# A change to a kernel

A Trainium2 kernel in Tile. Each change is traced through the code before it is run; then its result is given, and at the end why.

## The inputs

From the reference program:

~~~python
D_MODEL = 1024
BATCH = 1
SEQ = 2048
DEPTH = 1
DEC_BATCH = 1
DEC_SEQ = 4096
PAST_LEN = 128
D_MIX = D_MODEL
CHUNK = 128
A_HEADS = 4
A_WIDTH = 3 * D_MIX // 8
A_HEAD_DIM = A_WIDTH // A_HEADS
POOL_WINDOWS = (2, 4, 8, 16)
B_GROUPS = len(POOL_WINDOWS)
B_WIDTH = 3 * D_MIX // 8
B_GROUP_DIM = B_WIDTH // B_GROUPS
C_GROUPS = 4
C_WIDTH = D_MIX - A_WIDTH - B_WIDTH
C_GROUP_DIM = C_WIDTH // C_GROUPS
SPLIT_WIDTHS = (A_WIDTH, A_WIDTH, A_WIDTH, B_WIDTH, B_WIDTH, C_WIDTH, C_WIDTH)
IN_WIDTH = sum(SPLIT_WIDTHS)
EPS = 1e-6
kernel_name = "hybrid_sgu_pool_fourier_encoder"
_drawn_inputs = setup_inputs
def setup_inputs(seed: int = 0) -> dict:
    key = jax.random.key(seed)
    ks = jax.random.split(key, 14)
    f32 = jnp.float32
    nrm = lambda k, shape, s: (jax.random.normal(k, shape, f32) * s)
    return {
        "x_prompt": nrm(ks[0], (BATCH, SEQ, D_MODEL), 1.0),
        "x_sample": nrm(ks[1], (DEC_BATCH, DEC_SEQ, D_MODEL), 1.0),
        "pre_norm_g": 1.0 + nrm(ks[2], (DEPTH, D_MODEL), 0.05),
        "w_in": nrm(ks[3], (DEPTH, D_MODEL, IN_WIDTH), D_MODEL ** -0.5),
        "a_ln_g": 1.0 + nrm(ks[4], (DEPTH, A_WIDTH), 0.05),
        "a_ln_b": nrm(ks[5], (DEPTH, A_WIDTH), 0.02),
        "a_w_s": nrm(ks[6], (DEPTH, A_HEADS, CHUNK, CHUNK), CHUNK ** -0.5),
        "a_b_s": 1.0 + nrm(ks[7], (DEPTH, A_HEADS, CHUNK), 0.1),
        "b_w": nrm(ks[8], (DEPTH, B_GROUPS, B_GROUP_DIM, B_GROUP_DIM), B_GROUP_DIM ** -0.5),
        "b_scale": 1.0 + nrm(ks[9], (DEPTH, B_WIDTH), 0.1),
        "c_w": nrm(ks[10], (DEPTH, C_GROUPS, C_GROUP_DIM, C_GROUP_DIM), C_GROUP_DIM ** -0.5),
        "w_out": nrm(ks[11], (DEPTH, D_MIX, D_MODEL), D_MIX ** -0.5),
        "post_norm_g": 1.0 + nrm(ks[12], (DEPTH, D_MODEL), 0.05),
    }
def setup_inputs(seed=0):
    import zlib
    import numpy as np
    out = dict(_drawn_inputs(seed))
    spreads = {}
    factors = {'a_ln_g': 3.569, 'a_ln_b': 7.547}
    for name, (base, spread) in spreads.items():
        noise = np.random.default_rng([zlib.crc32(name.encode()), seed]).standard_normal(out[name].shape)
        drawn = base * np.exp(spread * noise) if base else spread * noise
        out[name] = __import__('jax').numpy.asarray(drawn.astype(out[name].dtype))
    for name, factor in factors.items():
        out[name] = (out[name] * factor).astype(out[name].dtype)
    return out
~~~

## The kernel

This version passes the check below. Parts that the changes do not touch are left out, as marked.

~~~python
import math
from contextlib import ExitStack
import numpy as np
import concourse.bass as bass
import concourse.tile as tile
from concourse import mybir
from concourse._compat import with_exitstack
F32 = mybir.dt.float32
F32R = mybir.dt.float32r
AF = mybir.ActivationFunctionType
ALU = mybir.AluOpType
P = 128
D = 1024
NK = D // P
TB = 512
NCH = TB // P
HB = TB // 2
SB = 2 * TB
SEQS = (4096, 2048)
# ... lines 20 to 24 left out
POOL_ORDER = np.concatenate([np.arange(256), np.arange(288, 384), np.arange(256, 288)])
# ... lines 26 to 59 left out
):
# ... lines 61 to 71 left out
    w0g, wpa, e0, rpool, e1 = pool("w0g", 2), pool("wpa", 12), pool("e0", 1), pool("rpool", 1), pool("e0b", 1)
# ... lines 73 to 75 left out
        return psum.tile(list(shape), F32, tag="ps", name=name)
# ... lines 77 to 107 left out
    def split(src, hi, lo, pool_lo=False):
        last_cast[0] = nc.scalar.copy(hi, src)
        return (nc.gpsimd if pool_lo else nc.vector).tensor_sub(lo, src, hi.bitcast(F32))
    def mm3(ps, lh, ll, rh, rl, first, last):
        nc.tensor.matmul(ps, lh, rh, start=first, stop=False, skip_group_check=True)
        nc.tensor.matmul(ps, lh, rl, start=False, stop=False, skip_group_check=True)
        last_product[0] = nc.tensor.matmul(ps, ll, rh, start=False, stop=last, skip_group_check=True)
    ORDER = ("P1", "P2", "X1", "X2", "Y1", "X3", "Y2")
# ... lines 116 to 122 stand in the diff
        eng.tensor_sub(b22, b22, b11)
        eng.tensor_sub(b21, b21, b22)
    def operands(quads, s1, make, order, sum_engines, prepare=None, store=None):
        a11, a12, a21, a22 = quads
        e = sum_engines
        src = {"P1": a11, "P2": a12, "X1": a11, "X2": a21, "Y1": s1, "X3": a22, "Y2": a12}
        for m in order:
            if m == "P1":
                if prepare:
                    prepare(0)
                op = make(a11, m)
# ... lines 134 to 139 left out
                if store:
                    store("Y1", s1)
                yield op
                continue
            elif m == "X1" and order[0] == "P1":
                e[1].tensor_sub(a11, s1, a11)
                if store:
                    store("X1", a11)
            elif m == "X2":
                e[2].tensor_sub(a21, a22, a11)
                if store:
                    store("X2", a21)
            elif m == "Y1":
                e[3].tensor_sub(a12, a12, a11)
                if store:
                    store("Y2", a12)
            yield make(src[m], m)
    last_split = [None]
    def make_operand(name, pool_lo=()):
        def make(src, m):
            hi = hpool.tile([P, 4, HB], F32R, tag="h", name=f"{name}_{m}h")
            lo = hpool.tile([P, 4, HB], F32R, tag="h", name=f"{name}_{m}l")
            last_split[0] = split(src.rearrange("p (k t) -> p k t", k=4), hi, lo, m in pool_lo)
            return hi, lo
        return make
    class Pair:
        def __init__(self, w, name, sb_pool, bufs=3):
# ... lines 167 to 197 left out
    def run_wide(pairs, m, op, c11, c12, c21, c22, f11=None, f21=None, s1=None):
        f21, s1 = f21 or nc.scalar.copy, s1 or c11
        pss = [pr.product(m, op) for pr in pairs]
        for t, ps in enumerate(pss):
# ... lines 202 to 217 left out
    fpool = mpool = mtpool = None
    def ftile(name, shape, dt=F32):
        return fpool.tile(list(shape), dt, tag="f", name=name, bufs=7)
    o_d, zz_d = [], []
    for s, S in enumerate(SEQS):
        o_d.append({})
        zz_d.append({S: z_d[s]})
        L = S
# ... lines 226 to 249 left out
    def square_piece(b, xs, a, i, eng):
# ... lines 251 to 253 left out
        src = xs[2 * a + i // 2][:, (i % 2) * 2 * HB : (i % 2 + 1) * 2 * HB]
# ... lines 255 to 265 left out
        ps = bank(f"pss{name}", (P, NCH))[:, :n]
# ... lines 267 to 270 left out
    def rstd_rows(name, ps, more=None):
# ... lines 272 to 280 left out
    def row_squares(b):
        ss = e0.tile([P, 2 * NCH], F32, tag="ss8", name=f"ss8_{b}", bufs=2)
        for c in range(NCH):
# ... lines 284 to 286 left out
            for h in range(2):
                half = t[:, h * TB : (h + 1) * TB]
# ... lines 289 to 294 left out
        ps = bank(f"prb{b}")
# ... lines 296 to 305 left out
    def keep_operand(b):
        def store(m, t):
            nc.sync.dma_start(op_d[b, OUT_ORDER.index(m)], t)
        return store
    def normaliser(b, xs, rbc):
        def normalise(q, ks=range(4)):
            a, kh = q // 2, q % 2
            for k in ks:
                sl = slice(k * HB, (k + 1) * HB)
# ... lines 315 to 321 left out
    def row_tile(name):
        return rpool.tile([P, D], F32, tag="wrow", name=name, bufs=2)
# ... lines 324 to 362 left out
        ps = bank(f"pfc{m}").rearrange("p (k c) -> p k c", k=4)
# ... lines 364 to 373 left out
        for part in weight_parts(m, fold_fourier(m)):
# ... lines 375 to 381 left out
    def split_low(part, eng=nc.vector):
        eng.tensor_sub(part[2], part[0], part[1].bitcast(F32))
    class Chunks:
        def __init__(self, c, name):
            self.c, self.name, self.ps = c, name, {}
        def product(self, m, op):
# ... lines 388 to 393 left out
            sl = slice(self.c * P, (self.c + 1) * P)
# ... lines 395 to 399 left out
    class Block:
# ... lines 401 to 412 left out
        def steps(self, m, op):
# ... lines 414 to 423 left out
        def after(self, m):
            for u in self.units:
                ps = u.ps[m[0]]
                if m == "P1":
                    u.s1 = u.small("s1")
                    nc.scalar.copy(u.s1, ps)
# ... lines 430 to 432 left out
                elif m == "P2":
                    nc.scalar.activation(self.vf[u.c][:, 0:192], ps[:, 0:192], AF.Gelu_apprx_tanh)
                    zt = e1.tile([P, P], F32, tag="zt", name=f"zt{u.name}", bufs=2)
                    nc.scalar.copy(zt, ps[:, 192:320])
                    s, t0 = in_seq(chunk(self.b, u.c))
                    nc.sync.dma_start(z_d[s][t0 : t0 + P, 0:P], zt)
                elif m == "X2":
                    u.u3 = u.small("u3")
                    nc.vector.tensor_add(u.u3, ps, u.s1)
                elif m == "Y1":
                    nc.vector.tensor_add(u.u3, ps, u.u3)
                    self.finish(u.u3, u.c + 2, 1)
                elif m == "X3":
# ... lines 446 to 452 left out
            lo_, hi_ = slice(0, HB), slice(HB, TB)
            if m == "P1":
                cgp.s1 = cgp.small("s1")
                nc.scalar.copy(cgp.s1, ps)
# ... lines 457 to 459 left out
            elif m == "P2":
                nc.scalar.copy(cgts[:, 0, lo_], ps)
            elif m == "X2":
                cgp.u3 = cgp.small("u3")
                nc.vector.tensor_add(cgp.u3, ps, cgp.s1)
            elif m == "Y1":
                nc.vector.tensor_add(cgts[:, 1, hi_], ps, cgp.u3)
            elif m == "X3":
                nc.vector.tensor_add(cgts[:, 0, hi_], ps, cgp.s1)
            elif m == "Y2":
                nc.vector.tensor_add(cgts[:, 1, lo_], ps, cgp.u2)
# ... lines 471 to 477 stand in the diff
        if low:
            nc.vector.tensor_sub(hl[1][:, ks], x, hl[0][:, ks].bitcast(F32))
        else:
            nc.scalar.copy(hl[0][:, ks], x)
# ... lines 482 to 490 left out
    def rest_of_weights(i):
        split_weights(("X2", "Y2", "Y1", "X3")[i])
        if i in (1, 2):
            for quads, eng in ((wv, nc.gpsimd), (cwq, nc.vector), (wcg, nc.gpsimd)):
                weight_sum(quads, i + 1, eng)
    k01, k23 = slice(0, 2), slice(2, 4)
    nblk = Block(0)
    V, G, A = nc.vector, nc.gpsimd, nc.scalar
    with tc.manual_schedule(engines={E.PE, E.DVE, E.Activation, E.Pool}):
# ... lines 500 to 502 left out
        rows = sum_rows("00", [add_rest(sqa, V)])
        rr = rstd_rows("00", rows)
# ... lines 505 to 528 left out
        steps = nblk.steps("P1", op1)
        next(steps)
        split_low(parts2[2], G)
        rows = sum_rows("01", [add_rest(sqb, V)])
# ... lines 533 to 546 left out
        steps = nblk.steps("P2", op2)
# ... lines 548 to 561 left out
        for ks, sl in ((k01, slice(0, TB)), (k23, slice(TB, 2 * TB))):
# ... lines 563 to 587 left out
    def fold_pool_weights(h):
# ... lines 589 to 597 left out
        for i in range(2):
# ... lines 599 to 602 left out
            nc.scalar.copy(o[:, 4 * i : 4 * i + 4], ps)
        for t, c, d, n in POOLED[h]:
            nc.sync.dma_start(wb_d[t].rearrange("p (k c) -> p k c", k=NK)[:, :, c : c + n], o[:, :, d : d + n])
        yield
    W_H0, W_H1 = slice(0, TB), slice(TB, 2 * TB)
    def place(name, m, i):
        return wall_d[name][OUT_ORDER.index(m)][:, i]
    def sum_weights(name, i, ra, rb):
# ... lines 611 to 618 left out
        for m, q in zip(("Y1", "X2", "X3", "X1"), quads):
            nc.sync.dma_start(place(name, m, i), q)
        yield
# ... lines 622 to 625 left out
    for b in range(NB):
        blk = nblk
        if b + 1 < NB:
            nxs = load_x(b + 1, xt, "p")
            nblk = Block(b + 1)
        for i, m in enumerate(ORDER):
            op = ready.pop(0)
            if b > 0 or i > 2:
                blk.product(m, op)
            if b == 0 and 0 < i < 4:
                rest_of_weights(i)
            if b > 0 or i > 1:
                blk.after(m)
            if i < 5:
                if b > 0 or i > 0:
                    ready.append(next(stream))
            elif b + 1 < NB:
# ... lines 643 to 649 stand in the diff
            if i == 0 and b + 1 < NB:
                nsq = row_squares(b + 1)
            if i == 2 and b + 1 < NB:
                nrbc = statistics(b + 1, nsq)
            if i in (1, 5):
                run_background(1)
        for c in range(NCH):
            nc.sync.dma_start(vn_d[chunk(b, c) // P], blk.vf[c])
        nc.scalar.activation(blk.cgts, blk.cgts, AF.Silu)
        for a in range(2):
            s, t0 = in_seq(chunk(b, 2 * a))
            nc.sync.dma_start(
                gc_d[s][:, t0 : t0 + HB].rearrange("(j p) t -> p j t", p=P), blk.cgts[:, :, a * HB : (a + 1) * HB]
# ... lines 663 to 669 left out
    wpool = {m: keep(f"w{m}", 2) for m in ("P1", "X1", "P2", "X2", "Y1", "X3", "Y2")}
# ... lines 671 to 673 left out
    fpool, mpool = pool("fpool", 1), pool("mpool", 1)
    last_pool = phase.enter_context(ExitStack())
    e1 = last_pool.enter_context(tc.tile_pool(name="e1", bufs=1, reuse_waits="tile"))
# ... lines 677 to 680 left out
    def load_operand(j):
        if j < len(todo):
            n, b, m = todo[j]
            lo = lp[j % 3].tile([P, 2, 4, HB], F32R, tag="l", name=f"{n}{b}_{m}l")
            for h in range(2):
                nc.sync.dma_start(
                    lo[:, h].bitcast(F32).rearrange("p k t -> p (k t)"), op_d[2 * b + h, OUT_ORDER.index(m)]
                )
            whole[j] = lo
    def cut_operand(j):
        if j < len(todo):
            n, b, m = todo[j]
# ... lines 693 to 699 stand in the diff
        lo, hi = (wpool[m].tile([P, 3, 4, P], F32R, tag="w", name=f"w{name}{m}{x}") for x in "lh")
        dst = lo.bitcast(F32).rearrange("p t k c -> p t (k c)")
        if name == "b" and m[0] == "P":
            src = wb_d[:, :, (W_H0, W_H1)[m == "P2"]].rearrange("t p c -> p t c")
        else:
            src = wall_d[name][OUT_ORDER.index(m)]
        nc.sync.dma_start(dst, src)
        raw[m] = lo, hi
# ... lines 708 to 715 stand in the diff
            self.load, self.pre, self.compute, self.store = load, pre, compute, store
    steps, at = [], [-2]
    def part(i, what):
        if 0 <= i < len(steps) and getattr(steps[i], what):
# ... lines 720 to 730 stand in the diff
    ws = mpool.tile([P, 4, P], F32, name="ws")
    ttab = mpool.tile([P, 3, P], F32, name="ttab")
    def table_steps():
        st = {}
        def load():
            nc.sync.dma_start(lng, ln_g)
            nc.sync.dma_start(lnb, ln_b)
            nc.sync.dma_start(ws, ws_t)
            st["bs"] = ftile("bs", (P, P))
            for h in range(4):
                nc.sync.dma_start(st["bs"][32 * h : 32 * h + 32], b_s[h].partition_broadcast(32))
        def compute():
            prs = wide_bank("G", "prs")[:, 0:P]
            for h in range(4):
                nc.tensor.matmul(prs[32 * h : 32 * h + 32], ones, ws[:, h], start=True, stop=True)
            rsum = ftile("rsum", (P, P))
            nc.scalar.copy(rsum, prs)
            for t in range(3):
                nc.vector.scalar_tensor_tensor(ttab[:, t], rsum, lnb[:, t : t + 1], st["bs"], ALU.mult, ALU.add)
        def load_mix():
            st["ab"] = ftile("cwa", (P, 2, P)), ftile("cwb", (P, 2, P))
            for t, src in zip(st["ab"], (cw_a, cw_b)):
                nc.sync.dma_start(t, src.rearrange("j p c -> p j c"))
        def compute_mix():
            for pair in range(2):
                a, b = (t[:, pair] for t in st["ab"])
                wf = mpool.tile([P, P], F32, name=f"cmf{pair}")
                wh = mpool.tile([P, 2, P], F32R, name=f"cmh{pair}")
                wl = mpool.tile([P, 2, P], F32R, name=f"cml{pair}")
                nc.vector.scalar_tensor_tensor(a, b, sgn, a, ALU.mult, ALU.add)
                nc.vector.tensor_scalar_mul(wf, a, sgn)
                split(wf, wh[:, 0], wl[:, 0])
                split(a, wh[:, 1], wl[:, 1])
                cmix.append((wf, wh, wl))
        return [Step(compute, load), Step(compute_mix, load_mix), Step(), Step()]
    cmix = []
    def fold_steps(s, L, r):
        R, H = L // 1024, L // 512
        src = zz_d[s][L]
        nm = f"{s}_{L}_{r}"
        cos, sin = slice(0, NCOS), slice(NCOS, P)
        flat = lambda t: t.rearrange("p a g c -> p a (g c)")
        lo, hi, ol, oh = [], [], [], []
        def load():
            for i in range(2):
                for lst, j in ((lo, r + i * R), (hi, r + i * R + H)):
                    t = ftile(f"fz{nm}{i}{j}", (P, 2, 2, P))
                    nc.sync.dma_start(flat(t), quad(src, j))
                    lst.append(t)
        def compute():
            ol.extend(ftile(f"fo{nm}{i}", (P, 2, 2, P), F32R) for i in range(2))
            o = [t.bitcast(F32) for t in ol]
            for a in range(2):
                for dst, i, ch, flip in ((0, 0, cos, 0), (1, 1, cos, 0), (0, 1, sin, 0), (1, 0, sin, 1)):
                    x, y = (hi[i], lo[i]) if flip else (lo[i], hi[i])
                    nc.vector.tensor_sub(o[dst][:, a, :, ch], x[:, a, :, ch], y[:, a, :, ch])
            for i in range(2):
                nc.vector.tensor_add(lo[i], lo[i], hi[i])
                oh.append(ftile(f"fh{nm}{i}", (P, 2, 2, P), F32R))
                split(o[i], oh[i], ol[i])
            if L == 1024:
                nc.vector.tensor_sub(hi[0], lo[0], lo[1])
                nc.vector.tensor_add(lo[0], lo[0], lo[1])
        def store():
            for i in range(2):
                for x, t in enumerate((oh[i], ol[i])):
                    for g in range(2):
                        nc.sync.dma_start(o_d[s][L][r + i * R, g][:, x], t[:, :, g].bitcast(F32))
                if L > 1024:
                    nc.sync.dma_start(quad(zz_d[s][L // 2], r + i * R), flat(lo[i]))
# ... lines 801 to 807 stand in the diff
                nc.sync.dma_start(place(name, m, i), src)
        return Step(copy)
    copies = [copy_step("a", t, w2[t][:, W_H0], w2[t][:, W_H1], w2[3 + t][:, W_H1]) for t in range(3)]
    copies += [copy_step("o", k, w_o[k][:, W_H0], w_o[k + 4][:, W_H0], w_o[k + 4][:, W_H1]) for k in range(4)]
    copies += [Step(), Step(), Step()]
    T_of = {}
    def transform_steps(s, pair):
        S = SEQS[s]
        out = []
        def open_t():
            T_of[(s, pair)] = fpool.tile([P, SEQS[0] // 2 + 1], F32, tag="T", name=f"T{s}_{pair}")
        L = S
        while L >= 1024:
            out.extend(level_steps(s, L, pair, open_t if L == S else None))
# ... lines 822 to 827 stand in the diff
    def level_steps(s, L, pair, open_t):
        S = SEQS[s]
        c, R, M = S // L, L // 512, L // 4
        N = max(M // 2, 256)
        mats = {4096: m4, 2048: m2, 1024: m1}[L]
        nm = f"{s}_{L}_{pair}"
# ... lines 834 to 836 left out
        def load(r, es):
            if 0 in es:
                ops[r] = ftile(f"o{nm}{r}", (P, 2, 2, P), F32R)
                nc.sync.dma_start(ops[r].bitcast(F32), o_d[s][L][r, pair])
            if wide:
                m = mtpool.tile([P, 2, N], F32R, tag="mt", name=f"mt{nm}{r}{es[0]}")
                nc.sync.dma_start(m.bitcast(F32), mats[r, :, es[0]])
                ms[r, es[0]] = m[:, 0], m[:, 1]
            else:
                m = mtpool.tile([P, 2, 2, N], F32R, tag="mt", name=f"mt{nm}{r}")
                nc.sync.dma_start(m.bitcast(F32), mats[r])
                ms.update({(r, e): (m[:, e, 0], m[:, e, 1]) for e in range(2)})
        def compute(r, es):
            if r == 0 and 0 in es:
                pss.extend(wide_bank("G", f"pd{nm}{e}") for e in range(2 if split_eo else 1))
# ... lines 852 to 857 left out
        def finish():
            if open_t:
                open_t()
            T = T_of[(s, pair)]
            Q = M // 4
            if split_eo:
                pe, po = pss
                ev = ftile(f"ev{nm}", (P, N))
                eg = ftile(f"eg{nm}", (P, N))
                nc.scalar.copy(ev, pe[:, :N])
                nc.scalar.activation(eg, pe[:, :N], AF.Copy, scale=sgn)
                E_, O_ = slice(0, Q), slice(Q, 2 * Q)
# ... lines 870 to 888 left out
    def base_step(s, pair, which):
        S = SEQS[s]
        tab, n, k0, step = ((t512, P, S // 512, S // 256), (t256, P + 1, 0, S // 256))[which]
        nm = f"{s}_{pair}_{which}"
        st = {}
        def load():
            st["o"] = ftile(f"ob{nm}", (P, 2, P))
            nc.sync.dma_start(st["o"], o_d[s][512][which][:, :, pair * P : pair * P + P])
            for trig in range(2):
                st[trig] = ftile(f"tab{nm}{trig}", (P, 2, n))
                nc.sync.dma_start(st[trig], tab[trig])
        def compute():
            T = T_of[(s, pair)]
            pc, psn = wide_bank("G", f"pbc{nm}"), wide_bank("G", f"pbs{nm}")
            for trig, ps in enumerate((pc, psn)):
                for e in range(2):
                    nc.tensor.matmul(ps[:, :n], st["o"][:, e], st[trig][:, e], start=e == 0, stop=e == 1)
            m = ftile(f"bm{nm}", (P, n))
            nc.scalar.activation(m, pc[:, :n], AF.Copy, scale=mcos)
# ... lines 908 to 910 left out
        return Step(compute, load)
    def mix_steps(s, pair, kb):
        S = SEQS[s]
        scale = 1.0 / math.sqrt(S)
        nm = f"{s}_{pair}_{kb}"
        rows = slice(pair * P, pair * P + P)
        skip = 1 if kb == 0 else 0
        n = TB - skip
        spans = ((0, TB, slice(kb * TB, (kb + 1) * TB)), (skip, n, slice(S - (kb + 1) * TB + 1, S - (kb + 1) * TB + 1 + n)))
        st = {}
        def prepare():
            T = T_of[(s, pair)]
            for d in range(2):
                st[d] = ftile(f"gm{nm}{d}", (P, TB))
                nc.sync.dma_start(st[d][:, : spans[d][1]], gc_d[s][rows, spans[d][2]])
            src = T[:, kb * TB : (kb + 1) * TB]
            st["h"], st["l"] = ftile(f"th{nm}", (P, TB), F32R), ftile(f"tl{nm}", (P, TB), F32R)
            nc.scalar.activation(src, src, AF.Copy, scale=scale)
            split(src, st["h"], st["l"])
        def compute():
            wf, wh, wl = cmix[pair]
            for d in range(2):
                ps = wide_bank("G", f"pmx{nm}{d}")
                mm3(ps, wh[:, d], wl[:, d], st["h"], st["l"], True, True)
                g = st[d]
                if d == 0:
                    nc.vector.tensor_mul(g, g, ps)
                else:
                    nc.vector.tensor_mul(g[:, :n], g[:, :n], ps[:, skip:][:, ::-1])
        def store():
# ... lines 941 to 964 stand in the diff
            steps.extend(transform_steps(s, pair))
    stores, tail = [], []
    def flush(lst):
# ... lines 968 to 977 stand in the diff
        cut_operand(j + 1)
        op = cut.pop(j)
        ps = pairs[0].product(m, op)
# ... lines 981 to 986 stand in the diff
            f()
        for f in fill_b:
            f()
        evict(1, ps)
        beside()
        last = pairs[2].product(m, op)
        if then:
            then()
        tail.append(lambda: evict(2, last))
# ... lines 996 to 1007 left out
    zl = [edge[:, 72 + 24 * t : 96 + 24 * t] for t in range(3)]
    ends = [edge[:, 24 * t : 24 * t + 24] for t in range(3)]
    def pool_means(z, n, t, name, corr_at=None):
        V = nc.vector
        a = e1.tile([P, TB + 16], F32, tag="a", name=f"pa{name}", bufs=6)
        b = e1.tile([P, TB + 16], F32, tag="w", name=f"pb{name}", bufs=2)
        V.tensor_add(a[:, 1 : n + 16], z[:, 0 : n + 15], z[:, 1 : n + 16])
# ... lines 1015 to 1036 stand in the diff
            self.s, self.t0 = in_seq(b * SB)
# ... lines 1038 to 1043 stand in the diff
        def new_z(self, h):
            for t in range(3):
                self.z[h][t] = zt = e1.tile([P, TB + 16], F32, tag="z", name=f"zb{self.b}_{h}_{t}", bufs=5)
                if h == 1:
                    nc.scalar.copy(zt[:, 0:16], self.z[0][t][:, TB : TB + 16])
                elif self.t0 == 0:
                    nc.gpsimd.memset(zt[:, 0:16], 0.0)
                else:
                    nc.scalar.copy(zt[:, 0:16], ends[t][:, 0:16])
        def new_g(self, h):
            self.new(self.g, h, "g", 8, 6)
            if h == 0:
                for t in range(3):
                    if self.t0 == 0:
                        nc.gpsimd.memset(self.g[0][t][:, 0:8], 0.0)
                    else:
                        nc.scalar.copy(self.g[0][t][:, 0:8], ends[t][:, 16:24])
        def silu(self, h):
            for t in range(3):
                nc.scalar.activation(self.g[h][t][:, 8:], self.g[h][t][:, 8:], AF.Silu)
                if h == 0:
# ... lines 1065 to 1074 stand in the diff
        def gate(self, h):
            for t in range(3):
                y = self.pooled[h][t][:, 8 : TB + 8]
                nc.vector.tensor_mul(y, y, self.g[h][t][:, 0:TB])
                rows = slice(t * P, (t + 1) * P)
                th = self.t0 + h * TB
                if th == 0:
                    stores.append(lambda y=y, rows=rows: nc.sync.dma_start(yb_d[self.s][rows, 0 : TB - 8], y[:, 8:]))
                else:
                    stores.append(
                        lambda y=y, rows=rows: nc.sync.dma_start(yb_d[self.s][rows, th - 8 : th + TB - 8], y)
                    )
        def close_sequence(self):
            S = SEQS[self.s]
            if self.t0 + SB < S:
                return
# ... lines 1091 to 1097 stand in the diff
                )
        def evict(self, m, t, ps):
            z, g = self.z, self.g
            if m == "P1":
                nc.scalar.copy(z[0][t][:, 16:], ps)
            elif m == "X1":
                nc.scalar.copy(g[0][t][:, 8:], ps)
            elif m == "P2":
                nc.vector.tensor_add(z[0][t][:, 16:], ps, z[0][t][:, 16:])
            elif m == "X2":
                nc.scalar.copy(g[1][t][:, 8:], ps)
            elif m == "Y1":
                nc.vector.tensor_add(g[1][t][:, 8:], ps, g[1][t][:, 8:])
            elif m == "X3":
                nc.scalar.copy(z[1][t][:, 16:], ps)
            else:
                nc.vector.tensor_add(g[0][t][:, 8:], ps, g[0][t][:, 8:])
    before = None
    for b in range(NB // 2):
        blk = PoolBlock(b)
# ... lines 1118 to 1133 stand in the diff
            cuts, loads = [], []
            if b == 0 and i < 5:
                cuts.append(lambda i=i: cut_wide_weights(WIDE["b"][i + 2]))
            if b == NB // 2 - 1 and i > 0:
# ... lines 1138 to 1144 stand in the diff
            self.b = b
            self.u, self.ga, self.v, self.ln, self.pm = [None] * 2, [None] * 2, [None] * 2, [None] * 2, [None] * 2
        def new(self, tag, h):
            (self.u if tag == "u" else self.ga)[h] = [
                e1.tile([P, TB], F32, tag=f"{tag}{h}", name=f"{tag}a{self.b}_{h}_{t}", bufs=3) for t in range(3)
            ]
        def load_v(self, h):
            n = 2 * self.b + h
            self.v[h] = []
            for c in range(NCH):
                t = e1.tile([P, 384], F32, tag="v", name=f"vn{n}_{c}", bufs=8)
                nc.sync.dma_start(t, vn_d[n * NCH + c])
                self.v[h].append(t)
        def stats(self, h, cs):
            if cs[0] == 0:
                w = e1.tile([P, 176], F32, tag="lnst", name=f"lnst{self.b}_{h}")
# ... lines 1161 to 1164 left out
            st, mv, va, rv, nb = self.ln[h]
            for c in cs:
                for hd in range(4):
                    j = c * 4 + hd
                    nc.vector.bn_stats(st[:, j], self.v[h][c][:, 96 * hd : 96 * hd + 96])
                    nc.vector.bn_aggr(mv[:, j], st[:, j])
# ... lines 1171 to 1173 left out
        def normalise(self, h):
            st, mv, va, rv, nb = self.ln[h]
            nc.vector.scalar_tensor_tensor(nb, mv[:, :, 0], -1.0, rv, ALU.mult, ALU.mult)
            for c in range(NCH):
                for hd in range(4):
                    j = c * 4 + hd
                    v_ = self.v[h][c][:, 96 * hd : 96 * hd + 96]
                    nc.scalar.activation(v_, v_, AF.Identity, bias=nb[:, j : j + 1], scale=rv[:, j : j + 1])
        def mix(self, h):
            self.pm[h] = []
            for t in range(3):
                pm = wide_bank("BA"[h], f"pm{self.b}_{h}_{t}")
# ... lines 1186 to 1210 left out
        def silu(self, h):
            for t in range(3):
                nc.scalar.activation(self.ga[h][t], self.ga[h][t], AF.Silu)
        def gate(self, h):
            s, t0 = in_seq(self.b * SB + h * TB)
            for t in range(3):
                nc.vector.tensor_mul(self.u[h][t], self.u[h][t], self.ga[h][t])
                stores.append(
                    lambda u=self.u[h][t], t=t: nc.sync.dma_start(ya_d[s][t * P : (t + 1) * P, t0 : t0 + TB], u)
                )
        def evict(self, m, t, ps):
            u, ga = self.u, self.ga
            if m == "P1":
                nc.scalar.copy(u[1][t], ps)
            elif m == "X1":
                nc.scalar.copy(ga[0][t], ps)
            elif m == "P2":
                nc.vector.tensor_add(u[0][t], ps, u[1][t])
            elif m == "X2":
                nc.scalar.copy(ga[1][t], ps)
            elif m == "X3":
                nc.scalar.activation(u[1][t], ps, AF.Gelu_apprx_tanh)
            elif m == "Y1":
                nc.vector.tensor_add(ga[1][t], ps, ga[1][t])
            else:
                nc.vector.tensor_add(ga[0][t], ps, ga[0][t])
    def places():
        for m in WIDE["a"]:
            for x in "hl":
                t = wpool[m].tile([P, 3, TB], F32R, tag="w", name=f"wo{m}{x}")
                yield from (t[:, i] for i in range(3))
        for n in ("l1", "l2"):
            t = spare[n].tile([P, 4, TB], F32R, tag="l", name=f"wo{n}")
            yield from (t[:, i] for i in range(4))
        t = wpool["more"].tile([P, 6, TB], F32R, name="wo_more")
        yield from (t[:, i] for i in range(6))
    place_of = places()
    wo, wo_raw = {}, {}
    def load_out_weights(m):
        hi, lo = ([next(place_of) for _ in range(4)] for _ in range(2))
        for k in range(4):
            nc.sync.dma_start(lo[k].bitcast(F32), wall_d["o"][OUT_ORDER.index(m)][:, k])
        wo_raw[m] = hi, lo
# ... lines 1254 to 1260 stand in the diff
        t0 += (q % 2) * HB
        ts_ = slice(t0, t0 + HB)
        v1, v2 = (
            (yp if i == 2 and yp else mtpool).tile([P, 4, HB], F32, tag="mt", name=f"y{i}_{q}") for i in (1, 2)
        )
        rows = lambda ap, a, n: ap[a * P : (a + n) * P, ts_].rearrange("(k p) t -> p k t", p=P)
        nc.sync.dma_start(v1[:, 0:3], rows(ya_d[s], 0, 3))
        nc.sync.dma_start(v1[:, 3:4], rows(yb_d[s], 0, 1))
        nc.sync.dma_start(v2[:, 0:2], rows(yb_d[s], 1, 2))
        nc.sync.dma_start(v2[:, 2:4], rows(yc_d[s], 0, 2))
# ... lines 1271 to 1273 left out
    def make_y(name, pool_lo):
        def make(src, m):
            i = made[0]
            made[0] += 1
            if i % 2 == 0:
                p_, tag = yp[i // 2 % 3]
                two[0] = p_.tile([P, 2, 2, 4, P], F32R, tag=tag, name=f"{name}_{m}")
            h = two[0][:, i % 2]
            split(src, h[:, 0], h[:, 1], m in pool_lo)
            return h
        return make
    NS = NTOK // HB
    first_y = []
    def y_stream():
        for q in range(NS):
            if q == 0:
                quads = first_y
                s3 = mtpool.tile([P, 4, HB], F32, tag="mt", name="ys3_0")[:, :, 0:P]
            else:
                s3 = xtile(f"ys3_{q}").rearrange("p (k t) -> p k t", k=4)[:, :, 0:P]
            ops = operands(quads, s3, make_y(f"yo{q}", ("Y2",)), OUT_ORDER, SUMSY if q else (nc.vector,) * 4)
            for i, op in enumerate(ops):
                if q + 1 < NS and i == (0 if q else 4):
                    quads = load_y(q + 1, wpool["y"])
                yield op
    stream = y_stream()
    ready = []
    def next_y():
        ready.append(next(stream))
    prev, nxt = before, MixBlock(0)
    for b in range(NB // 2):
        blk = nxt
        pairs = [Wide(t, f"a{b}_{t}") for t in range(3)]
        fa = {
# ... lines 1308 to 1311 left out
        fb = {i: [] for i in range(7)}
        fb[6].append(lambda: blk.gate(1))
        ld = {i: [] for i in range(7)}
        ct = {i: [] for i in range(7)}
        then = {3: lambda: blk.mix(0), 5: lambda: blk.mix(1)}
        fa[2].append(lambda: blk.normalise(0))
        fa[3].append(lambda: blk.stats(1, range(2)))
        fb[3].append(lambda: blk.stats(1, range(2, 4)))
        fa[4].append(lambda: blk.normalise(1))
        if b == 0:
            ld[1].append(lambda: blk.load_v(1))
            fb[1].append(lambda: blk.stats(0, range(4)))
            ct[0].append(lambda: cut_wide_weights("X3"))
            ld[0].append(lambda: load_wide_weights("a", "Y2"))
            ct[1].append(lambda: cut_wide_weights("Y2"))
        else:
            fa[0] += [lambda p=prev: p.silu(0)]
            fb[0] += [lambda p=prev: p.gate(0), lambda: blk.stats(0, range(2))]
            ld[0].append(lambda: blk.load_v(1))
            fa[1].append(lambda: blk.stats(0, range(2, 4)))
# ... lines 1332 to 1334 left out
        else:
            for i, m in ((2, "P1"), (3, "X1"), (4, "P2"), (6, "X2")):
                ld[i].append(lambda m=m: load_out_weights(m))
                if m != "X2":
                    ct[i + 1].append(lambda m=m: cut_out_weights(m))
            ld[3].append(lambda: first_y.extend(load_y(0)))
            fb[5].append(next_y)
            fb[6].append(next_y)
        for i, m in enumerate(WIDE["a"]):
            ev = lambda t, ps, m=m, blk=blk: blk.evict(m, t, ps)
            j = 7 * (b + NB // 2) + i
            if b == 0 and i == 0:
                load_operand(j + 2)
                flush(stores)
                flush(tail)
                cut_operand(j + 1)
                op = cut.pop(j)
# ... lines 1352 to 1357 stand in the diff
                prev.gate(1)
                prev.close_sequence()
                flush(stores)
                last_pool.close()
                e1 = last_pool.enter_context(tc.tile_pool(name="e1c", bufs=1, reuse_waits="tile"))
                blk.new("u", 1)
                blk.load_v(0)
# ... lines 1365 to 1369 left out
            slot(j, pairs, ev, fa[i], fb[i], ld[i], then.get(i), ct[i])
        prev = blk
    flush(tail)
    next_y()
    next_y()
    prev.silu(0)
# ... lines 1376 to 1382 stand in the diff
    xpool, e3, e3b = pool("xpool3", 3), pool("e3", 1), pool("e3b", 1)
# ... lines 1384 to 1389 stand in the diff
        s, t0 = where(q // 2)
        t0 += (q % 2) * HB
        xsrc = (x_sample, x_prompt)[s]
        osrc = (out_sample, out_prompt)[s]
        cc = [e3.tile([P, D], F32, tag="cc", name=f"cc{q}_{c}", bufs=3) for c in range(2)]
        ss = e3.tile([P, 4], F32, tag="ss", name=f"ss{q}", bufs=2)
        ps = {}
        def square(src, j):
            junk = e3.tile([P, TB], F32, tag="junk", name=f"junk{q}_{j}")
            nc.scalar.activation(junk, src, AF.Square, accum_out=ss[:, j : j + 1])
        def rstd(c):
            ms = e3.tile([P, 1], F32, tag="oms", name=f"oms{q}_{c}", bufs=2)
            j = 2 * c
            nc.vector.tensor_scalar(ms, ss[:, j : j + 1], ss[:, j + 1 : j + 2], D * EPS, ALU.add, ALU.add)
            rr = e3.tile([P, 1], F32, tag="orr", name=f"orr{q}_{c}", bufs=2)
            nc.gpsimd.tensor_tensor(rr, ms, mhalf[:, 0:1], ALU.pow)
            return rr
        for i, m in enumerate(OUT_ORDER):
            op = ready.pop(0)
            if i == 2:
# ... lines 1410 to 1413 left out
                for c in range(2):
                    t = e3b.tile([P, D], F32, tag="xr", name=f"xr{q}_{c}", bufs=2)
# ... lines 1416 to 1424 left out
            if m == "P1":
                s1 = e3.tile([P, TB], F32, tag="s1", name=f"s1o{q}")
                nc.scalar.copy(s1, pa)
# ... lines 1428 to 1447 left out
            if q < NS - 1:
                if m in ("X3", "Y2"):
                    c = 1 if m == "X3" else 0
                    rr = rstd(c)
                    for j, hs in ((0, h0), (1, h1)):
                        src = ps["P"] if (c == 0 and j == 0) else cc[c][:, hs]
# ... lines 1454 to 1479 left out
def _odd_matrix(L, halves):
# ... lines 1481 to 1486 left out
    hi = _round12(a)
    lo = _round12(a - hi)
# ... lines 1489 to 1529 left out
def _layout(inp):
# ... lines 1531 to 1548 left out
    rows = np.concatenate([perm(wo[:384].T).T, wo[384:768][POOL_ORDER], wo[768:]])
# ... lines 1550 to 1561 left out
    for pair in range(2):
# ... lines 1563 to 1598 left out
~~~

## The check

Each version is built for the chip and then run in the instruction-level simulator with its race detector on. The run must end, and the outputs must be finite and agree with the reference within bounds. A version can fail by a data race, a semaphore race, a deadlock, NaN or inf, wrong values, a read of memory that it has not written, or a refusal by the build. The simulator fills memory that was never written with NaN and refuses most reads of bytes that still belong to an earlier tile. Tile gives a tile its slot at its first write; tiles of one tag take their slots in the order in which the code first writes them, while other ready work may be reordered; a deadlock over slots is found when the kernel is built. The race detector takes semaphore waits and drains, with what follows from them, as order. Queue order serves between TensorE's matmuls and transposes, except in the row-tile case below; on another engine it does not order a compute instruction's write after an earlier compute instruction's read, whatever the distance. It also counts as data races, when nothing orders them, two engines on one PSUM bank and 32-partition quadrant, reads included; two matmuls from different row tiles of one tiling mode into one bank and quadrant; and two Pool instructions in which different Q7 cores both read or both write the same 16 partitions, the cores being counted from each operand's start partition. A wait on an engine's compute instruction covers its earlier compute instructions. Most reads of SBUF or PSUM bytes last written under another tensor's name are refused, padding included.

## Change 1, to the kernel above

~~~diff
--- before.py
+++ after.py
@@ -116,7 +116,7 @@
     OUT_ORDER = ("P1", "X1", "P2", "X2", "Y1", "X3", "Y2")
     PREP = (2, 1, 3)
     SUMSY = (nc.vector, nc.gpsimd, nc.gpsimd, nc.gpsimd)
-    SUMS0 = (nc.gpsimd, nc.vector, nc.gpsimd, nc.gpsimd)
+    SUMS0 = (nc.vector,) * 4
     def weight_sums(b11, b12, b21, b22, eng):
         eng.tensor_sub(b11, b12, b11)
         eng.tensor_sub(b12, b22, b12)
@@ -471,7 +471,7 @@
     E = mybir.EngineType
     sq, rbc, ready = [None, None], [None, None], []
     norm = normaliser(0, xs, rbc)
-    make = make_operand("p0", ("X2", "X3"))
+    make = make_operand("p0")
     s1 = rpool.tile([P, 1024], F32, tag="s3", name="s3_0")
     def part_operand(src, hl, ks, low):
         x = src.rearrange("p (k t) -> p k t", k=4)[:, ks]
@@ -643,7 +643,7 @@
                 if i == 5:
                     xs = nxs
                     stream = operands(
-                        nxs, rpool.tile([P, 1024], F32, tag="s3", name=f"s3_{b + 1}"), make_operand(f"p{b + 1}", ("X2", "X3")),
+                        nxs, rpool.tile([P, 1024], F32, tag="s3", name=f"s3_{b + 1}"), make_operand(f"p{b + 1}"),
                         ORDER, SUMS0, normaliser(b + 1, nxs, nrbc), keep_operand(b + 1),
                     )
                 ready.append(next(stream))
@@ -693,7 +693,7 @@
             lo = whole.pop(j)
             hi = hp[j % 2].tile([P, 2, 4, HB], F32R, tag="h", name=f"{n}{b}_{m}h")
             for h in range(2):
-                split(lo[:, h].bitcast(F32), hi[:, h], lo[:, h], h == 1)
+                split(lo[:, h].bitcast(F32), hi[:, h], lo[:, h])
             cut[j] = hi, lo
     wts, raw = {}, {}
     def load_wide_weights(name, m):
@@ -708,8 +708,7 @@
     def cut_wide_weights(m):
         lo, hi = raw.pop(m)
         nc.scalar.copy(hi, lo.bitcast(F32))
-        for eng, sl in ((nc.vector, slice(0, 2)), (nc.gpsimd, slice(2, 3))):
-            eng.tensor_sub(lo[:, sl], lo[:, sl].bitcast(F32), hi[:, sl].bitcast(F32))
+        nc.vector.tensor_sub(lo, lo.bitcast(F32), hi.bitcast(F32))
         wts[m] = [(hi[:, t], lo[:, t]) for t in range(3)]
     class Step:
         def __init__(self, compute=None, load=None, pre=None, store=None):
@@ -720,11 +719,11 @@
             getattr(steps[i], what)()
     def beside():
         i = at[0]
-        if i <= len(steps):
-            part(i - 1, "store")
+        if i <= len(steps) + 1:
+            part(i - 2, "store")
             part(i + 2, "load")
             part(i, "compute")
-            part(i + 1, "pre")
+            part(i + 2, "pre")
             at[0] += 1
     lng = mpool.tile([P, 3], F32, name="lng")
     lnb = mpool.tile([P, 3], F32, name="lnb")
@@ -801,7 +800,7 @@
             if L == 1024:
                 nc.sync.dma_start(o_d[s][512][0], flat(hi[0]))
                 nc.sync.dma_start(o_d[s][512][1], flat(lo[0]))
-        return [Step(load), copies.pop(0), Step(compute), Step(store)]
+        return [Step(load), copies.pop(0), Step(compute, store=store), Step()]
     def copy_step(name, i, p1, p2, y2):
         def copy():
             for m, src in (("P1", p1), ("P2", p2), ("Y2", y2)):
@@ -822,6 +821,7 @@
             L //= 2
         for which in range(2):
             out.append(base_step(s, pair, which))
+        out.append(Step())
         for kb in range(S // 2 // TB):
             out.extend(mix_steps(s, pair, kb))
         return out
@@ -941,24 +941,25 @@
             for d in range(2):
                 nc.sync.dma_start(yc_d[s][rows, spans[d][2]], st[d][:, : spans[d][1]])
         def load_ny():
-            st["g"] = ftile(f"gny{nm}", (P, 1))
+            st["g"] = fpool.tile([P, 1], F32, tag="n", name=f"gny{nm}", bufs=4)
             nc.sync.dma_start(st["g"], gc_d[s][rows, S // 2 : S // 2 + 1])
+        def prepare_ny():
+            st["c"] = fpool.tile([P, 1], F32, tag="n", name=f"cny{nm}", bufs=4)
+            nc.scalar.activation(st["c"], T_of[(s, pair)][:, S // 2 : S // 2 + 1], AF.Copy, scale=scale)
         def compute_ny():
-            col_ = ftile(f"cny{nm}", (P, 1))
-            nc.scalar.activation(col_, T_of[(s, pair)][:, S // 2 : S // 2 + 1], AF.Copy, scale=scale)
             ps = wide_bank("G", f"pny{nm}")
-            nc.tensor.matmul(ps[:, 0:1], cmix[pair][0], col_, start=True, stop=True)
+            nc.tensor.matmul(ps[:, 0:1], cmix[pair][0], st["c"], start=True, stop=True)
             nc.vector.tensor_mul(st["g"], st["g"], ps[:, 0:1])
         def store_ny():
             nc.sync.dma_start(yc_d[s][rows, S // 2 : S // 2 + 1], st["g"])
         out = [Step(compute, None, prepare, store), Step()]
         if kb == S // 2 // TB - 1:
-            out[1] = Step(compute_ny, load_ny, None, store_ny)
+            out[1] = Step(compute_ny, load_ny, prepare_ny, store_ny)
         return out
     for f in ((0, 4096, 0), (0, 4096, 1), (0, 4096, 2), (0, 4096, 3), (1, 2048, 0), (1, 2048, 1),
               (0, 2048, 0), (0, 2048, 1), (1, 1024, 0), (0, 1024, 0)):
         steps.extend(fold_steps(*f))
-    steps[0:0] = table_steps()
+    steps[8:8] = table_steps()
     steps.extend([Step(), Step()])
     for s in range(2):
         for pair in range(2):
@@ -968,10 +969,11 @@
         fs, lst[:] = lst[:], []
         for f in fs:
             f()
-    def slot(j, pairs, evict, fill_a=(), fill_b=(), loads=(), then=None, cuts=()):
+    def slot(j, pairs, evict, fill_a=(), fill_b=(), loads=(), then=None, cuts=(), late=False):
         m = todo[j][2]
         load_operand(j + 2)
-        flush(stores)
+        if not late:
+            flush(stores)
         for f in loads:
             f()
         flush(tail)
@@ -981,6 +983,9 @@
         for f in fill_a:
             f()
         evict(0, ps)
+        if late:
+            done, stores[:] = stores[:late], stores[late:]
+            flush(done)
         beside()
         ps = pairs[1].product(m, op)
         for f in cuts:
@@ -1015,22 +1020,24 @@
         to = slice(8, n + 8)
         if t == 0:
             V.tensor_add(b[96:, to], a[96:, 7 : n + 7], a[96:, 9 : n + 9])
-            nc.scalar.copy(a[96:, to], b[96:, to])
+            rows, src = slice(96, P), b
         else:
             V.tensor_add(b[:, 2 : n + 15], a[:, 1 : n + 14], a[:, 3 : n + 16])
             if t == 1:
                 V.tensor_add(a[64:, to], b[64:, 6 : n + 6], b[64:, 10 : n + 10])
-                nc.scalar.copy(a[0:64, to], b[0:64, to])
+                rows, src = slice(0, 64), b
             else:
                 c = e1.tile([P, TB + 16], F32, tag="w", name=f"pc{name}", bufs=2)
                 V.tensor_add(c[:, 4 : n + 13], b[:, 2 : n + 11], b[:, 6 : n + 15])
                 V.tensor_add(a[0:96, to], c[0:96, 4 : n + 4], c[0:96, 12 : n + 12])
-                nc.scalar.copy(a[96:, to], c[96:, to])
+                rows, src = slice(96, P), c
+        nc.scalar.copy(a[rows, to], src[rows, to])
+        yield a
         if corr_at is not None:
             k, src = corr_at
             V.tensor_mul(a[:, k : k + 8], a[:, k : k + 8], corr_sb[:, 16 * t + src : 16 * t + src + 8])
         V.scalar_tensor_tensor(a[:, to], a[:, to], invw[t], z[:, to], ALU.mult, ALU.subtract)
-        return a
+        yield a
     class PoolBlock:
         def __init__(self, b):
             self.b = b
@@ -1038,6 +1045,7 @@
             self.z = [[None] * 3 for _ in range(2)]
             self.g = [[None] * 3 for _ in range(2)]
             self.pooled = [[None] * 3 for _ in range(2)]
+            self.half = {}
         def new(self, lst, h, tag, extra, bufs):
             for t in range(3):
                 lst[h][t] = e1.tile([P, TB + extra], F32, tag=tag, name=f"{tag}b{self.b}_{h}_{t}", bufs=bufs)
@@ -1065,10 +1073,13 @@
                     nc.scalar.copy(self.g[1][t][:, 0:8], self.g[0][t][:, TB : TB + 8])
                 else:
                     nc.scalar.copy(ends[t][:, 16:24], self.g[1][t][:, TB : TB + 8])
-        def means(self, h, t):
-            self.pooled[h][t] = pool_means(
+        def sums(self, h, t):
+            self.half[h, t] = pool_means(
                 self.z[h][t], TB, t, f"{self.b}_{h}_{t}", (16, 0) if self.t0 == 0 and h == 0 else None
             )
+            next(self.half[h, t])
+        def means(self, h, t):
+            self.pooled[h][t] = next(self.half[h, t])
         def keep_ends(self):
             for t in range(3):
                 nc.scalar.copy(ends[t][:, 0:16], self.z[1][t][:, TB : TB + 16])
@@ -1091,7 +1102,7 @@
             for t in range(3):
                 nc.gpsimd.memset(zl[t][:, 16:24], 0.0)
                 nc.gpsimd.tensor_copy(zl[t][:, 0:16], ends[t][:, 0:16])
-                a = pool_means(zl[t], 8, t, f"{self.b}_{t}l", (8, 8))
+                *_, a = pool_means(zl[t], 8, t, f"{self.b}_{t}l", (8, 8))
                 nc.vector.tensor_mul(a[:, 8:16], a[:, 8:16], ends[t][:, 16:24])
                 stores.append(
                     lambda a=a, t=t: nc.sync.dma_start(yb_d[self.s][t * P : (t + 1) * P, S - 8 : S], a[:, 8:16])
@@ -1118,16 +1129,18 @@
         pairs = [Wide(t, f"b{b}_{t}") for t in range(3)]
         p = before
         means = lambda who, h, t: lambda: who.means(h, t)
+        sums = lambda who, h, t: lambda: who.sums(h, t)
         fa = {
             0: [lambda: blk.new_z(0)], 1: [lambda: blk.new_g(0)], 2: [],
-            3: [lambda: blk.new_g(1), means(blk, 0, 0)], 4: [means(blk, 0, 2)],
-            5: [lambda: blk.new_z(1), lambda: blk.silu(1)], 6: [blk.keep_ends, means(blk, 1, 0)],
+            3: [lambda: blk.new_g(1), sums(blk, 0, 0)], 4: [sums(blk, 0, 2), means(blk, 0, 1)],
+            5: [lambda: blk.new_z(1), lambda: blk.silu(1)], 6: [blk.keep_ends, sums(blk, 1, 0)],
         }
         fb = {i: [] for i in range(7)}
-        fb[3], fb[6] = [means(blk, 0, 1)], [means(blk, 1, 1)]
+        fb[3], fb[6] = ([sums(blk, h, 1), means(blk, h, 0)] for h in range(2))
+        fb[4] = [means(blk, 0, 2)]
         if p:
-            fa[0] += [lambda: p.silu(0), lambda: p.means(1, 2)]
-            fb[0] += [lambda: p.gate(0)]
+            fa[0] += [lambda: p.sums(1, 2), lambda: p.means(1, 1), lambda: p.silu(0)]
+            fb[0] += [lambda: p.means(1, 2), lambda: p.gate(0)]
             fa[1] += [lambda: p.gate(1)]
             fa[2] += [p.close_sequence]
         for i, m in enumerate(WIDE["b"]):
@@ -1138,7 +1151,7 @@
                 loads.append(lambda i=i: load_wide_weights("a", WIDE["b"][i - 1]))
                 if i > 1:
                     cuts.append(lambda i=i: cut_wide_weights(WIDE["b"][i - 2]))
-            slot(7 * b + i, pairs, lambda t, ps, m=m, blk=blk: blk.evict(m, t, ps), fa[i], fb[i], loads, None, cuts)
+            slot(7 * b + i, pairs, lambda t, ps, m=m, blk=blk: blk.evict(m, t, ps), fa[i], fb[i], loads, None, cuts, 3)
         before = blk
     class MixBlock:
         def __init__(self, b):
@@ -1254,7 +1267,7 @@
     def cut_out_weights(m):
         hi, lo = wo_raw.pop(m)
         for k in range(4):
-            split(lo[k].bitcast(F32), hi[k], lo[k], k % 2 == 1)
+            split(lo[k].bitcast(F32), hi[k], lo[k])
         wo[m] = list(zip(hi, lo))
     def load_y(q, yp=None):
         s, t0 = where(q // 2)
@@ -1352,6 +1365,8 @@
                 pss = [pr.product(m, op) for pr in pairs]
                 for f in (*ld[0], *ct[0]):
                     f()
+                prev.means(1, 1)
+                prev.sums(1, 2)
                 prev.silu(0)
                 prev.means(1, 2)
                 prev.gate(0)
@@ -1376,7 +1391,7 @@
     prev.gate(0)
     flush(stores)
     cut_out_weights("X2")
-    assert at[0] > len(steps)
+    assert at[0] > len(steps) + 1
     by_hand.close()
     phase.close()
     wpool["more"], wpool["y"] = pool("wmore", 1), pool("ypool", 2)
@@ -1384,6 +1399,8 @@
     for m in ("Y1", "X3", "Y2"):
         load_out_weights(m)
         cut_out_weights(m)
+        if m == "Y1":
+            next_y()
     pgb = e3b.tile([P, D], F32, name="pgb")
     h0, h1 = slice(0, TB), slice(TB, D)
     for q in range(NS):
~~~

### Trace

1. The hunks, in order.
 - `SUMS0` becomes DVE four times.
 - `make_operand` loses `("X2", "X3")` twice, so the low parts in `h` tiles move from Pool to DVE.
 - `cut_operand`, `cut_wide_weights` and `cut_out_weights` do the same for `l`, `w` and `wo` tiles.
 - `beside` stores at `i - 2` and prepares at `i + 2`, and runs to `len(steps) + 1`.
 - The fold store becomes the `store` of its compute step.
 - `transform_steps` gets one empty `Step()`.
 - The `ny` tiles move from tag `f` to tag `n` (4 bufs), and `prepare_ny` is new.
 - The table steps move from index 0 to index 8.
 - `slot` gains `late`, which drains three stores after `evict(0)`.
 - `pool_means` becomes a generator with two yields, called through `sums` and `means` (tags `a` 6, `w` 2, `z` 5).
 - The hand-written slot calls them too. The assert grows by one, and one `next_y()` follows `Y1`.

2. Pool to DVE. Does a DVE instruction get an illegal operand? All operands are SBUF, and `tensor_sub(lo, lo.bitcast(F32), hi.bitcast(F32))` keeps shape [P, 3, 4, P] and in-place overlap at equal addresses. Reads and writes stay at the same program positions, so in code order moving an engine holds no slot longer. `m in pool_lo` with `()` is False. Both tensor inputs start at partition 0, so the quadrant hang described in the Trainium skill's VectorE page does not arise.

3. Trips of `beside`. `at` starts at -2, and `slot` calls `beside` after `evict(0)` and after `evict(1)`. With 12 blocks of 512 tokens there are 6·7 pool slots and 6·7 mix slots, two calls each, about 168. The known steps are 40 fold, 4 table, 2 empty, and per pair 2 base + 1 empty + 8 or 4 mix: 46 + 2·11 + 2·7 = 82. The levels are built in left-out lines; R is 8, 4 and 2, with some 25 steps per long pair and 8 per short one, giving about 148. That is under the 164 the assert allows, though the exact total cannot be formed.

4. Fold store order. Fold compute at index c now stores in call c + 2, where `part(i - 2, "store")` runs before the next fold's `load`, which is the compute of that same call. Fold (0,4096,3) has index 16+2 = 18 after the table shift and stores in call 20. (0,2048,0) starts at 28. (0,2048,1) has compute 34, stores in call 36, and (0,1024,0) loads in call 40. Each `zz_d` piece is written before it is loaded. The last fold computes at 42 and stores in call 44 before `load(46)`.

5. Tag `f`, seven slots, around the moved table. Fold 1 loads lo0, hi0, lo1, hi1 in call 4. Call 6 runs table `load` first: `bs` is the fifth. Then compute takes ol0 and ol1 (seven). `tensor_add(lo[i], lo[i], hi[i])` ends hi0, whose slot serves oh0, and hi1's serves oh1. The live set is bs, lo×2, ol×2, oh×2: seven.

6. Call 7 then runs `load_mix`, whose `cwa` finds no free slot. Is that a deadlock? The six fold tiles are released by fold 1's stores, in call 8, later in program order on the same SP queue. The visible `manual_schedule` names PE, DVE, Activation and Pool, not SP; the one behind `by_hand` is left out. The stores write no tag `f` tile and depend only on call 6, so as ready work they can go ahead of `cwa`. After them six slots serve cwa, cwb and `rsum`, which `compute` needs in call 8. It closes if SP is free to reorder; this is a real residual risk.

7. Mix steps. Base steps are at k and k+1, the empty one at k+2, the first mix at k+3. Its `prepare` runs in call k+1, after `part(i, "compute")` of base 1, so T is complete. Without the empty step it would have run too early. Tag `f` at mix index q: gm0, gm1 live until call q+2, th and tl end with compute, and four new tiles come in `pre`: six of seven. In call q+2 the store precedes the next `pre`. `prepare_ny` runs two calls before its compute and reads column S//2, outside every scaled range `kb*TB:(kb+1)*TB`. `g` and `c` are first written in load-then-pre order, two per pair out of four. The size is tiny.

8. Generator. `next(...)` in `sums` stops at the first `yield a` after the ACT copy; `means` reaches the second with or without `corr_at`. `*_, a =` exhausts it and keeps the same tile. `rows, src` are used before `k, src = corr_at` overwrites `src`. Both `w` tiles end before the first yield. Every (h, t) gets sums, then means: (0,0) fa3/fb3, (0,1) fb3/fa4, (0,2) fa4/fb4, (1,0) fa6/fb6, (1,1) fb6/next fa0, (1,2) next fa0/fb0. `gate(0)` comes after the last in fb0 and `gate(1)` in fa1.

9. Tag `z`, five slots. `blk.new_z(0)` comes first in fa0, while p's z1[1] and z1[2] still wait for their means: 2 + 3 = 5, which fits exactly. z1[0] ended in fb6. `new_z(1)` in fa5: three z0 tiles plus two new; the third takes z0[0], whose means was in fb3 and whose edge copy for t = 0 is just issued. No cycle.

10. Tag `a`, six slots, with late stores. At fa0 `sums(1, 2)` takes the sixth. fb0 `gate(0)` appends three stores; slot 1 appends three more, then drains the first three. `close_sequence` in fa2 needs three tiles: those three. Slot 2 drains pooled1, and slot 3 `sums(0,0)` uses a freed slot; slot 3 drains the closing stores. In these slots no DVE instruction waits for a store placed after it. The lambdas hold `y`, `rows`, and a per-call `th`, so delay does not change them.

11. Hand slot. `flush(stores)` is complete there; `prev.means(1, 1)`, `sums(1, 2)`, silu, `means(1, 2)`, `gate(0)` keep the order. Tiles of the closed `e1` are used before `last_pool.close()`.

12. Extra `next_y()`. Four operands were ahead, now five. The fifth is i = 4: `yp[4 // 2 % 3]` is the third pool, not yet used. It also triggers `load_y(1, wpool["y"])`, assigned a few lines earlier, and all y stores are flushed. Could the seventh operand, asked one slot earlier, need tile 0 before op 1's product, or could the stream run out at the end? The loop's own refill is in left-out lines, so this stays open; a refill after the product with a tolerant end closes it.

13. Weighing. The tag counts at `z` (5 of 5), `a` (6 of 6, outside the hand slot) and `f` close in program order except `cwa` in call 7, which closes by the stores being ready work outside the hand-ordered engines. The riskiest new access is that `cwa` load, then the extra `next_y()`; what closes the first is `manual_schedule(engines={E.PE, E.DVE, E.Activation, E.Pool})` leaving SP out, as far as the printed line shows. No certain fault was found, so the forecast is a pass, with deadlock as the main alternative.

Verdict before the run: it passes the check (chance of passing: 73 in 100).

### Result

The version deadlocked.

~~~text
DeadlockException: Deadlock detected!
Tile cwa_5993 (needed by I-5995, InstDMACopy from kernel.py::752) is waiting for a slot of tag 'f' of pool 'fpool' (bufs=7); all of that tag's slots are held by bs_5952, fh0_4096_10_5968, fh0_4096_11_5972, fo0_4096_10_5957, fo0_4096_11_5958, fz0_4096_101_5870, fz0_4096_115_5874.
If the tiles on a line above must be live at the same time, raise bufs= for their tag or give some of them another tag.
  line 1611, in kernel: with tile.TileContext(nc, schedule_with_timeline_sim=True) as tc:
~~~

## Trying a fix

Step 6 of the trace found this: `bs` and fold 1's two `fz`, two `fo` and two `fh` tiles are the seven holders named, and `cwa` is first written in call 7. Its stores come only in call 8, so `load_mix` has to follow them.

~~~diff
--- before.py
+++ after.py
@@ -762,5 +762,5 @@
                 split(a, wh[:, 1], wl[:, 1])
                 cmix.append((wf, wh, wl))
-        return [Step(compute, load), Step(compute_mix, load_mix), Step(), Step()]
+        return [Step(compute, load), Step(), Step(compute_mix, load_mix), Step()]
     cmix = []
     def fold_steps(s, L, r):
~~~

The mix tables sit at index 10, so call 8 runs fold 1's store first, then `load_mix`, then the table compute: `bs`, `cwa`, `cwb` and `rsum` make four of seven. `compute_mix` in call 10 precedes the next fold's loads in call 12. No index after the table moves. What remains is a hidden second fault, most likely at the extra `next_y()` or in left-out level lines; that weighs moderately. Chance of passing: 80 in 100.

The patched version passed the check.

The run confirms that following fold 1's stores with `load_mix` lets the build order the instructions and that the check then passes; the patched version was not run on a chip. The patch cures the fault and adds no `Step`. It gives up one call: `compute_mix` runs in call 10 instead of 9. Another place to mend would be a tag of their own for `cwa` and `cwb`, at a cost in space that no run tested.

## Why change 1 failed

The deciding rule is the check's own: a tile gets its slot at its first write, and tiles of one tag take theirs in code order. The blocked load and the stores that would free the slots are both `nc.sync` DMAs, and the deadlock shows that the stores did not pass the load. Likely the region behind `by_hand` keeps code order there; that line is left out. Before the change `steps[0:0]` ran these loads in calls -2 and -1, ahead of any fold tile.

On a chip. The build stops while the instructions are being ordered, so no program exists and nothing reaches a chip.

The trace in hindsight. Step 6 went wrong. Step 5 had counted seven live tiles, and step 6 saw the eighth find no slot, then closed the suspicion by assuming that the stores "can go ahead of `cwa`". Its support, `manual_schedule(engines={E.PE, E.DVE, E.Activation, E.Pool})`, belongs to the first-block section that runs the `nblk` steps; nothing printed carries its engine list over to the `by_hand` region. The step noted that this line was left out, and step 13 still rested the verdict on it.

What could be seen before the run: in call 7 seven tiles are held and `load_mix` asks for two more, `cwa` and `cwb`, so in code order the tag needs nine slots of seven. The release comes one call later on the same `nc.sync` queue. That closes only if the stores overtake. The check says that other ready work may be reordered, but no printed line shows whether the region behind `by_hand` leaves `nc.sync` free to do so.

These other counts hold on a recount: fold stores in calls 20, 36 and 44, 82 known steps, the `z` total, and the `a` total outside the hand slot. The patched version passed with the extra `next_y()` in place, so the trace's second worry was no fault in this check.

To carry over. When steps are moved in a software pipeline whose loads run two calls early and whose stores run two calls late, count each tag's live tiles in every call around the insertion. If a new tile needs a slot that only a later DMA of the same issuing queue releases, treat it as a likely deadlock unless that queue is known to be free to issue the later DMA first.
